# Start-up loads given a semaphore per transfer; first layer norm and the xv0 residual split rescheduled between VectorE and GpSimd

A Trainium2 kernel in raw Bass, reviewed for correctness before it was run.

## The reference

~~~python
import math
import jax, jax.numpy as jnp
from jax import lax
import numpy as np
D_MODEL = 1024
BATCH = 1
SEQ = 512
DEPTH = 1
MEM_LEN = 256
HEAD_DIM = 64
A_HEADS = 8
A_KV_HEADS = 2
A_HALF_WIN = 128
B_HEADS = 8
B_BRANCHES = ((128, 1), (512, 4), (2048, 16))
MIX_WIDTH = (A_HEADS + B_HEADS) * HEAD_DIM
IN_SIZES = (A_HEADS * HEAD_DIM, A_KV_HEADS * HEAD_DIM, A_KV_HEADS * HEAD_DIM,
            B_HEADS * HEAD_DIM, B_HEADS * HEAD_DIM, B_HEADS * HEAD_DIM)
N_BUCKETS = 32
MAX_DISTANCE = 1024
X_HEADS = 4
X_HEAD_DIM = D_MODEL // X_HEADS
N_GROUPS = 4
EXPERTS_PER_GROUP = 8
TOP_K = 2
D_EXPERT = 512
ALPHA = (2.0 * DEPTH) ** 0.25
BETA = (8.0 * DEPTH) ** -0.25
LN_EPS = 1e-5
NEG = -1e30
kernel_name = "hybrid_dilated_window_moe_encoder"
def layer_norm(x, g, b):
    xf = x.astype(jnp.float32)
    mu = jnp.mean(xf, -1, keepdims=True)
    var = jnp.mean(jnp.square(xf - mu), -1, keepdims=True)
    return ((xf - mu) * lax.rsqrt(var + LN_EPS) * g.astype(jnp.float32) + b.astype(jnp.float32)).astype(x.dtype)
def rms_norm(x, g):
    xf = x.astype(jnp.float32)
    return (xf * lax.rsqrt(jnp.mean(jnp.square(xf), -1, keepdims=True) + LN_EPS) * g.astype(jnp.float32)).astype(x.dtype)
def t5_bucket(rel):
    nb = N_BUCKETS // 2
    max_exact = nb // 2
    ret = (rel > 0).astype(np.int32) * nb
    n = np.abs(rel)
    n_safe = np.maximum(n, 1).astype(np.float64)
    large = max_exact + (np.log(n_safe / max_exact) / np.log(MAX_DISTANCE / max_exact)
                         * (nb - max_exact)).astype(np.int32)
    large = np.minimum(large, nb - 1)
    return (ret + np.where(n < max_exact, n, large)).astype(np.int32)
def banded_attention(q, k, v, half, dil, rel_bias, sink=None):
    B, S, H, Dh = q.shape
    Hk = k.shape[2]
    G = H // Hk
    n = S // dil
    nb = -(-n // half)
    n_pad = nb * half
    def to_sub(t):
        h = t.shape[2]
        t = t.reshape(B, n, dil, h, Dh).transpose(0, 2, 1, 3, 4)
        return t.reshape(B * dil, n, h, Dh)
    qs, ks, vs = to_sub(q), to_sub(k), to_sub(v)
    qs = jnp.pad(qs, ((0, 0), (0, n_pad - n), (0, 0), (0, 0)))
    kpad = ((0, 0), (half, n_pad - n + half), (0, 0), (0, 0))
    ks = jnp.pad(ks, kpad)
    vs = jnp.pad(vs, kpad)
    qb = qs.reshape(B * dil, nb, half, Hk, G, Dh)
    kb = ks.reshape(B * dil, nb + 2, half, Hk, Dh)
    vb = vs.reshape(B * dil, nb + 2, half, Hk, Dh)
    kw = jnp.concatenate([kb[:, :-2], kb[:, 1:-1], kb[:, 2:]], axis=2)
    vw = jnp.concatenate([vb[:, :-2], vb[:, 1:-1], vb[:, 2:]], axis=2)
    scores = jnp.einsum('bnqhgd,bnchd->bnhgqc', qb, kw,
                        preferred_element_type=jnp.float32) * (Dh ** -0.5)
    rel_sub = np.arange(3 * half)[None, :] - half - np.arange(half)[:, None]
    band = np.abs(rel_sub) <= half
    key_pos = np.arange(nb)[:, None] * half - half + np.arange(3 * half)[None, :]
    key_ok = (key_pos >= 0) & (key_pos < n)
    mask = band[None] & key_ok[:, None, :]
    bias = rel_bias[t5_bucket(dil * rel_sub)].astype(jnp.float32)
    bias = bias.reshape(half, 3 * half, Hk, G).transpose(2, 3, 0, 1)
    logits = jnp.where(mask[None, :, None, None], scores + bias[None, None], NEG)
    if sink is not None:
        sink_col = jnp.broadcast_to(sink.astype(jnp.float32).reshape(1, 1, Hk, G, 1, 1),
                                    logits.shape[:-1] + (1,))
        lse = jax.nn.logsumexp(jnp.concatenate([logits, sink_col], -1), axis=-1)
    else:
        lse = jax.nn.logsumexp(logits, axis=-1)
    p = jnp.exp(logits - lse[..., None])
    o = jnp.einsum('bnhgqc,bnchd->bnqhgd', p.astype(v.dtype), vw)
    o = o.reshape(B * dil, n_pad, H, Dh)[:, :n].reshape(B, dil, n, H, Dh)
    o = o.transpose(0, 2, 1, 3, 4).reshape(B, S, H, Dh)
    lse = lse.transpose(0, 1, 4, 2, 3).reshape(B * dil, n_pad, H)[:, :n]
    lse = lse.reshape(B, dil, n, H).transpose(0, 2, 1, 3).reshape(B, S, H)
    return o, lse
def hybrid_mixer(h, w_in, rel_bias, sink_a, norm_a_g, norm_b_g, w_out):
    B, S, _ = h.shape
    proj = h @ w_in
    splits = [int(s) for s in np.cumsum(IN_SIZES)[:-1]]
    qa, ka, va, qb, kb, vb = jnp.split(proj, splits, axis=-1)
    qa = qa.reshape(B, S, A_HEADS, HEAD_DIM)
    ka = ka.reshape(B, S, A_KV_HEADS, HEAD_DIM)
    va = va.reshape(B, S, A_KV_HEADS, HEAD_DIM)
    qb = qb.reshape(B, S, B_HEADS, HEAD_DIM)
    kb = kb.reshape(B, S, B_HEADS, HEAD_DIM)
    vb = vb.reshape(B, S, B_HEADS, HEAD_DIM)
    oa, _ = banded_attention(qa, ka, va, A_HALF_WIN, 1, rel_bias[:, :A_HEADS], sink_a)
    outs, lses = [], []
    for win, dil in B_BRANCHES:
        o, l = banded_attention(qb, kb, vb, (win // 2) // dil, dil, rel_bias[:, A_HEADS:])
        outs.append(o)
        lses.append(l)
    wts = jax.nn.softmax(jnp.stack(lses), axis=0)
    ob = jnp.sum(wts[..., None] * jnp.stack(outs).astype(jnp.float32), axis=0).astype(h.dtype)
    ya = rms_norm(oa.reshape(B, S, A_HEADS * HEAD_DIM), norm_a_g)
    yb = rms_norm(ob.reshape(B, S, B_HEADS * HEAD_DIM), norm_b_g)
    return jnp.concatenate([ya, yb], axis=-1) @ w_out
def memory_cross_attention(h, mem, wq, wkv, wo):
    B, S, _ = h.shape
    M = mem.shape[1]
    q = (h @ wq).reshape(B, S, X_HEADS, X_HEAD_DIM)
    k, v = jnp.split(mem @ wkv, 2, axis=-1)
    k = k.reshape(B, M, X_HEADS, X_HEAD_DIM)
    v = v.reshape(B, M, X_HEADS, X_HEAD_DIM)
    s = jnp.einsum('bshd,bmhd->bhsm', q, k, preferred_element_type=jnp.float32) * (X_HEAD_DIM ** -0.5)
    p = jax.nn.softmax(s, axis=-1)
    o = jnp.einsum('bhsm,bmhd->bshd', p.astype(v.dtype), v).reshape(B, S, D_MODEL)
    return o @ wo
def hierarchical_moe(h, w_group, b_group, w_router, b_router, w_gate, w_up, w_down):
    B, S, D = h.shape
    xt = h.reshape(B * S, D)
    T = xt.shape[0]
    g_logits = (xt @ w_group).astype(jnp.float32) + b_group.astype(jnp.float32)
    g_prob = jax.nn.softmax(g_logits, axis=-1)
    _, g_idx = lax.top_k(g_logits, 1)
    g_p = jnp.take_along_axis(g_prob, g_idx, axis=-1)
    e_logits = ((xt @ w_router).astype(jnp.float32) + b_router.astype(jnp.float32))
    e_logits = e_logits.reshape(T, N_GROUPS, EXPERTS_PER_GROUP)
    e_sel = jnp.take_along_axis(e_logits, g_idx[:, :, None], axis=1)[:, 0]
    top_v, top_i = lax.top_k(e_sel, TOP_K)
    top_w = jax.nn.softmax(top_v, axis=-1)
    e_gate = jnp.sum(jax.nn.one_hot(top_i, EXPERTS_PER_GROUP, dtype=jnp.float32) * top_w[..., None], axis=1)
    gate = jax.nn.one_hot(g_idx[:, 0], N_GROUPS, dtype=jnp.float32)[:, :, None] * (g_p[:, :, None] * e_gate[:, None, :])
    y = jnp.zeros((T, D), jnp.float32)
    for g in range(N_GROUPS):
        for e in range(EXPERTS_PER_GROUP):
            hid = jax.nn.silu(xt @ w_gate[g, e]) * (xt @ w_up[g, e])
            y = y + ((gate[:, g, e:e + 1].astype(hid.dtype) * hid) @ w_down[g, e]).astype(jnp.float32)
    return y.astype(h.dtype).reshape(B, S, D)
def setup_inputs(seed: int = 0) -> dict:
    key = jax.random.key(seed)
    ks = jax.random.split(key, 32)
    f32 = jnp.float32
    L, D = DEPTH, D_MODEL
    nrm = lambda k, shape, scale: jax.random.normal(k, shape, f32) * scale
    gain = lambda k, shape: 1.0 + 0.02 * jax.random.normal(k, shape, f32)
    col_scale = np.concatenate([np.full(s, BETA if i in (2, 5) else 1.0, np.float32)
                                for i, s in enumerate(IN_SIZES)])
    xkv_scale = np.concatenate([np.ones(D, np.float32), np.full(D, BETA, np.float32)])
    return {
        "x": jax.random.normal(ks[0], (BATCH, SEQ, D), f32),
        "mem": jax.random.normal(ks[1], (BATCH, MEM_LEN, D), f32),
        "ln_in_g": gain(ks[2], (D,)),
        "ln_in_b": nrm(ks[3], (D,), 0.02),
        "w_in": nrm(ks[4], (L, D, sum(IN_SIZES)), D ** -0.5) * jnp.asarray(col_scale),
        "rel_bias": nrm(ks[5], (N_BUCKETS, A_HEADS + B_HEADS), 0.5),
        "sink_a": nrm(ks[6], (L, A_HEADS), 0.5),
        "norm_a_g": gain(ks[7], (L, A_HEADS * HEAD_DIM)),
        "norm_b_g": gain(ks[8], (L, B_HEADS * HEAD_DIM)),
        "w_out": nrm(ks[9], (L, MIX_WIDTH, D), MIX_WIDTH ** -0.5 * BETA),
        "ln1_g": gain(ks[10], (L, D)),
        "ln1_b": nrm(ks[11], (L, D), 0.02),
        "xq": nrm(ks[12], (L, D, D), D ** -0.5),
        "xkv": nrm(ks[13], (L, D, 2 * D), D ** -0.5) * jnp.asarray(xkv_scale),
        "xo": nrm(ks[14], (L, D, D), D ** -0.5 * BETA),
        "ln2_g": gain(ks[15], (L, D)),
        "ln2_b": nrm(ks[16], (L, D), 0.02),
        "w_group": nrm(ks[17], (L, D, N_GROUPS), D ** -0.5),
        "b_group": nrm(ks[18], (L, N_GROUPS), 0.01),
        "w_router": nrm(ks[19], (L, D, N_GROUPS * EXPERTS_PER_GROUP), D ** -0.5),
        "b_router": nrm(ks[20], (L, N_GROUPS * EXPERTS_PER_GROUP), 0.01),
        "w_gate": nrm(ks[21], (L, N_GROUPS, EXPERTS_PER_GROUP, D, D_EXPERT), D ** -0.5 * BETA),
        "w_up": nrm(ks[22], (L, N_GROUPS, EXPERTS_PER_GROUP, D, D_EXPERT), D ** -0.5 * BETA),
        "w_down": nrm(ks[23], (L, N_GROUPS, EXPERTS_PER_GROUP, D_EXPERT, D), D_EXPERT ** -0.5 * BETA),
        "ln3_g": gain(ks[24], (L, D)),
        "ln3_b": nrm(ks[25], (L, D), 0.02),
    }
def reference(x, mem, ln_in_g, ln_in_b, w_in, rel_bias, sink_a, norm_a_g, norm_b_g, w_out,
              ln1_g, ln1_b, xq, xkv, xo, ln2_g, ln2_b, w_group, b_group, w_router, b_router,
              w_gate, w_up, w_down, ln3_g, ln3_b):
    h = layer_norm(x, ln_in_g, ln_in_b)
    for l in range(DEPTH):
        mix = hybrid_mixer(h, w_in[l], rel_bias, sink_a[l], norm_a_g[l], norm_b_g[l], w_out[l])
        h = layer_norm(ALPHA * h + mix, ln1_g[l], ln1_b[l])
        xa = memory_cross_attention(h, mem, xq[l], xkv[l], xo[l])
        h = layer_norm(ALPHA * h + xa, ln2_g[l], ln2_b[l])
        ff = hierarchical_moe(h, w_group[l], b_group[l], w_router[l], b_router[l],
                              w_gate[l], w_up[l], w_down[l])
        h = layer_norm(ALPHA * h + ff, ln3_g[l], ln3_b[l])
    return h
_drawn_inputs = setup_inputs
def setup_inputs(seed=0):
    import zlib
    import numpy as np
    out = dict(_drawn_inputs(seed))
    spreads = {}
    factors = {'sink_a': 8.0,
     'norm_a_g': 8.0,
     'norm_b_g': 21.417,
     'ln1_g': 2.797,
     'ln1_b': 2.748,
     'ln2_g': 2.786,
     'ln2_b': 2.78,
     'b_group': 8.0,
     'b_router': 25.195,
     'ln3_g': 8.239,
     'ln3_b': 8.016}
    for name, (base, spread) in spreads.items():
        noise = np.random.default_rng([zlib.crc32(name.encode()), seed]).standard_normal(out[name].shape)
        drawn = base * np.exp(spread * noise) if base else spread * noise
        out[name] = __import__('jax').numpy.asarray(drawn.astype(out[name].dtype))
    for name, factor in factors.items():
        out[name] = (out[name] * factor).astype(out[name].dtype)
    return out
~~~

## The kernel before

This version failed with a semaphore race:

~~~text
SemaphoreRace: PE (I-2755) waits for semaphore $100 mem_in >= 16, which can be met by SP (I-60) (incremented it to 16) and also by SP (I-61) (incremented it to 32): on hardware the wait may pass after either.
~~~

Parts that the change does not touch are left out, as marked.

~~~python
from contextlib import ExitStack
import concourse.bass as bass
from concourse import mybir
F32 = mybir.dt.float32
F32R = mybir.dt.float32r
BF16 = mybir.dt.bfloat16
I32 = mybir.dt.int32
U32 = mybir.dt.uint32
ALU = mybir.AluOpType
ACT = mybir.ActivationFunctionType
AX = mybir.AxisListType.X
P = 128
D = 1024
KC = D // P
SEQ = 512
NT = SEQ // P
MEM = 256
MT = MEM // P
HD = 64
XH, XD = 4, 256
NG, EG = 4, 8
NE = NG * EG
FE = 512
FC = FE // P
NR = NG + NE
ALPHA = 2.0 ** 0.25
EPS = 1e-5
BIG = 1e30
HALF = 64
UNIT = 4096
LEVELS = SEQ // P
COLS = (LEVELS + 1) * NE
OOB = 4096
TZW = 896
TZ0 = 384
PLAN = [("memT", 4, "BB", None), ("bias", 2, "DD", None), ("xk", 8, "AD", None), ("xv", 4, "AD", None),
        ("hT", 8, "BB", None), ("qa", 4, "AD", None), ("ka", 1, "A", None), ("va", 1, "D", None), ("qb", 4, "AD", None),
        ("kb", 4, "AD", None), ("vb", 4, "AD", None), ("yT", 4, "BB", (4, 5, 4, 5)), ("yT", 4, "BB", (6, 7, 4, 5)),
        ("mix", 7, "DD", None), ("h1T", 4, "BB", (4, 5, 6, 7)), ("mix", 1, "DD", None), ("h1T", 4, "BB", (4, 5, 6, 7)),
        ("xq", 4, "AD", None), ("xq", 4, "AD", (4, 5, 6, 7)), ("xo", 7, "DD", None), ("h2T", 4, "AD", (5, 6, 7, 5)),
        ("xo", 1, "DD", None), ("h2T", 4, "AD", None)]
JOBS, EVAC, BANK, _ring = {}, "", [], 0
for _name, _n, _engines, _banks in PLAN:
    for _i in range(_n):
        JOBS.setdefault(_name, []).append(len(EVAC))
        EVAC += _engines[_i % 2]
        BANK.append(_banks[_i] if _banks else _ring % 4)
        _ring += not _banks
def job_of(name, i):
    return JOBS[name][i]
def evacs(engine, job):
    return sum(letter in (engine, "B") for letter in EVAC[:job + 1])
SLABS = ["xk0", "xk1", "xv0", "xv1", "qa", "kava", "qb", "kb", "vb", "wo0", "wo1", "xq0", "xq1", "xo0", "xo1"]
LAST = dict(xk0=job_of("xk", 3), xk1=job_of("xk", 7), xv0=job_of("xv", 1), xv1=job_of("xv", 3), qa=job_of("qa", 3),
            kava=job_of("va", 0), qb=job_of("qb", 3), kb=job_of("kb", 3), vb=job_of("vb", 3), wo0=job_of("mix", 3),
            wo1=job_of("mix", 7), xq0=job_of("xq", 3), xq1=job_of("xq", 7), xo0=job_of("xo", 3), xo1=job_of("xo", 7))
LOADS = {"xk0": 4}
STAGES = 3
PIECES = 4
POOL_SLABS = ["xv0", "xv1", "xq0", "xo1"]
PAIRS = [("A", j) for j in range(4)] + [("B", j) for j in range(4)]
def head_of(pair, hb):
    group, j = PAIRS[pair]
    return 2 * j + hb + (8 if group == "B" else 0)
def keys_of(pair, tile):
    if PAIRS[pair][0] == "B":
        return list(range(NT))
    return [k for k in (tile - 1, tile, tile + 1) if 0 <= k < NT]
def build(nc, x, mem, ln_in_g, ln_in_b, w_in, rel_bias, sink_a, norm_a_g, norm_b_g, w_out, ln1_g, ln1_b,
          xq, xkv, xo, ln2_g, ln2_b, w_group, b_group, w_router, b_router, w_gate, w_up, w_down,
          ln3_g, ln3_b, bucket_onehot, band_mask, out):
    h2_dram = nc.dram_tensor("h2_dram", (SEQ, D), F32, kind="Internal").ap()
    y_dram = nc.dram_tensor("y_dram", (2 * SEQ, D), F32, kind="Internal").ap()
    bias_dram = nc.dram_tensor("bias_dram", (16, 1024), F32, kind="Internal").ap()
    wk = lambda w, a, b: w[0, :, a:b].rearrange("(k p) n -> p k n", p=P)
    slab_src = {"xk0": wk(xkv, 0, 512), "xk1": wk(xkv, 512, 1024), "xv0": wk(xkv, 1024, 1536),
                "xv1": wk(xkv, 1536, 2048), "qa": wk(w_in, 0, 512), "kava": wk(w_in, 512, 768),
                "qb": wk(w_in, 768, 1280), "kb": wk(w_in, 1280, 1792), "vb": wk(w_in, 1792, 2304),
                "wo0": wk(w_out, 0, 512), "wo1": wk(w_out, 512, 1024), "xq0": wk(xq, 0, 512),
                "xq1": wk(xq, 512, 1024), "xo0": wk(xo, 0, 512), "xo1": wk(xo, 512, 1024)}
    gate_src = w_gate.rearrange("a g e (k p) n -> (a g e) p k n", p=P)
    up_src = w_up.rearrange("a g e (k p) n -> (a g e) p k n", p=P)
    down_src = w_down.rearrange("a g e (k p) n -> (a g e) p k n", p=P)
    with ExitStack() as ctx:
        def sb(name, shape, dt=F32):
            return ctx.enter_context(nc.sbuf_tensor(name, shape, dt))
        def sem(name):
            return ctx.enter_context(nc.semaphore(name))
        PS = ctx.enter_context(nc.psum_tensor("PS", [P, 8, 512], F32))
# ... lines 90 to 92 left out
        Q = sb("Q", [P, 9216])
        def parts(name, start, floats):
            return nc.alloc_sbuf_tensor_at(name, [P, floats], F32R, offset=arena + 4 * start, align_bytes=32)
        unit = lambda u: units[:, u * UNIT:(u + 1) * UNIT]
        slab = lambda s: unit(SLABS.index(s) % STAGES).rearrange("p (k n) -> p k n", k=KC)
        w_lo = parts("w_lo", 0, STAGES * UNIT)
        w_hi = parts("w_hi", STAGES * UNIT, 2 * UNIT)
        slab_lo = lambda i: w_lo[:, (i % STAGES) * UNIT:(i % STAGES + 1) * UNIT].rearrange("p (k n) -> p k n", k=KC)
        slab_hi = lambda i: w_hi[:, (i % 2) * UNIT:(i % 2 + 1) * UNIT].rearrange("p (k n) -> p k n", k=KC)
        aT_lo = parts("aT_lo", 5 * UNIT, UNIT)[:, :].rearrange("p (k s) -> p k s", k=KC)
# ... lines 103 to 105 left out
        H = sb("H", [P, NT, D])
        aT_hi = parts("aT_hi", 6 * UNIT, 4096)[:, :].rearrange("p (k s) -> p k s", k=KC)
        h2T = R2[:, :].rearrange("p (k s) -> p k s", k=KC)
        Y = R2[:, :].rearrange("p (t f) -> p t f", t=NT)
        comb = R2[:, :].rearrange("p (b r f) -> p b r f", b=2, r=2)
        in_q = lambda name, start, floats: parts(name, 6 * UNIT + 4096 + start, floats)[:, :].rearrange("p (k s) -> p k s", k=KC)
        memR = Q[:, 0:2048].rearrange("p (t f) -> p t f", t=MT)
        memT_hi = in_q("memT_hi", 2048, 2048)
        memT_lo = in_q("memT_lo", 4096, 2048)
# ... lines 115 to 122 left out
        XKV = sb("XKV", [P, 4096])
        xkT = XKV[:, 0:2048].rearrange("p (k s) -> p k s", k=KC)
        xv = XKV[:, 2048:4096].rearrange("p (t f) -> p t f", t=MT)
        lnG = sb("lnG", [P, D])
        kaT = lambda g: Q[:, 2048:2560] if g == 0 else lnG[:, 0:512]
        lnB = sb("lnB", [P, D])
        XW = sb("XW", [P, 3072])
# ... lines 130 to 133 left out
        xprob = lambda h: (XW[:, 0:1024] if h % 2 == 0 else lnG[:, :]).rearrange("p (t m) -> p t m", t=NT)
        xprobT = XW[:, 1024:3072].rearrange("p (b m s) -> p b m s", b=2, m=MT)
        ident = sb("ident", [P, P])
        relb = sb("relb", [32, 16])
# ... lines 138 to 168 left out
        tmp = XW[:, 1584:1712].rearrange("p (t c) -> p t c", t=NT)
        first = XW[:, 1712:1840].rearrange("p (t c) -> p t c", t=NT)
        second = XW[:, 1840:1968].rearrange("p (t c) -> p t c", t=NT)
        small = XW[:, 1968:2016].rearrange("p (n t) -> p n t", t=NT)
        countJ = XW[0:1, 2048:2048 + COLS].bitcast(I32)
        n_pairs = XW[0:1, 2210:2211].bitcast(I32)
        lev = XW[0:1, 2212:2216]
        chosen = XW[:, 2240:2304].bitcast(BF16).rearrange("p (t c) -> p t c", t=NT)
        gatew = sb("gatew", [P, NT, 2])
        router_w = sb("router_w", [P, KC, NR])
        router_b = sb("router_b", [P, NR])
        iota_e = sb("iota_e", [P, NE])
        iota_s = sb("iota_s", [P, P], BF16)
        before = sb("before", [P, P], BF16)
        ones = sb("ones", [P, P], BF16)
        numbers = sb("numbers", [P, NT, 3], BF16)
        idxf = sb("idxf", [P, 5])
        gidx = sb("gidx", [P, 2], U32)
        sidx = sb("sidx", [P, 2], U32)
        sidx_next = sb("sidx_next", [P, 2])
        mem_in, small_in, gain_in, table_in = map(sem, ["mem_in", "small_in", "gain_in", "table_in"])
        x_in = [sem(f"x_in{t}") for t in range(NT)]
        lng_in = [sem(f"lng_in{i}") for i in range(4)]
        slab_in = [sem(f"slab_in{i}") for i in range(STAGES)]
        hi_ok, lo_dve, lo_pool = map(sem, ["hi_ok", "lo_dve", "lo_pool"])
        ident_ok = sem("ident_ok")
        consts_ok = sem("consts_ok")
        job_done = sem("job_done")
        evac_act = sem("evac_act")
        evac_dve = sem("evac_dve")
        bias_out = sem("bias_out")
        toep_a_in = sem("toep_a_in")
        toep_b_in = [sem(f"toep_b_in{i}") for i in range(4)]
        var_ok, rstd_ok, h_ok = map(sem, ["var_ok", "rstd_ok", "h_ok"])
        s_done, l_done, e_done, t_done, pv_done = map(sem, ["s_done", "l_done", "e_done", "t_done", "pv_done"])
        pt_act, pt_dve = map(sem, ["pt_act", "pt_dve"])
        sinkd_ok, sinke_ok, y_ok = map(sem, ["sinkd_ok", "sinke_ok", "y_ok"])
        ssq_ok, rms_ok, yn_ok = map(sem, ["ssq_ok", "rms_ok", "yn_ok"])
        xs_done, xm_done, xe_done, xp_done, xt_done = map(sem, ["xs_done", "xm_done", "xe_done", "xp_done", "xt_done"])
        xpt_act, xpt_dve, xpv_done, xo_act, xo_dve = map(sem, ["xpt_act", "xpt_dve", "xpv_done", "xo_act", "xo_dve"])
        dve_chain, pool_chain, act_chain = map(sem, ["dve_chain", "pool_chain", "act_chain"])
        out_done = sem("out_done")
        router_in = sem("router_in")
        gate_in = [sem(f"gate_in{u}") for u in range(2)]
        up_in = [sem(f"up_in{u}") for u in range(2)]
        down_in = [sem(f"down_in{u}") for u in range(2)]
        h2_out = sem("h2_out")
        logits_done, gexp_in, gexp_ok, chosen_ok, pos_done, table_ok = map(
            sem, ["logits_done", "gexp_in", "gexp_ok", "chosen_ok", "pos_done", "table_ok"])
        pick_ok, idxmm_done, idx_ok, sidx_ok = map(sem, ["pick_ok", "idxmm_done", "idx_ok", "sidx_ok"])
        row_in = [sem(f"row_in{u}") for u in range(2)]
        row_out = [sem(f"row_out{u}") for u in range(2)]
        xt2_done, xgt_act, xgt_dve, ht_done, hidt_ok = map(sem, ["xt2_done", "xgt_act", "xgt_dve", "ht_done", "hidt_ok"])
        gu_done, silu_ok, hid_ok, down_done, ya_ok, yd_ok = (
            [sem(f"{name}{s}") for s in range(2)]
            for name in ("gu_done", "silu_ok", "hid_ok", "down_done", "ya_ok", "yd_ok"))
        dve_loop, alpha_ok, comb_used, pool_turn = map(sem, ["dve_loop", "alpha_ok", "comb_used", "pool_turn"])
        comb_in = [sem(f"comb_in{u}") for u in range(2)]
        block = ctx.enter_context(nc.Block())
        def waits_evac(eng, job):
            eng.wait_ge(evac_act, evacs("A", job))
            eng.wait_ge(evac_dve, evacs("D", job))
        def first_pair(p):
            return isinstance(p, int) and p == 0
        def col_of(p, u):
            return slice(2 * p + u, 2 * p + u + 1) if isinstance(p, int) else bass.ds(p * 2 + u, 1)
        def flipped(ap):
            return ap.rearrange("p (t s) -> p t s", s=P)[:, :, ::-1]
        def tiles(ap):
            return ap.rearrange("p (t s) -> p t s", s=P)
        def piece(ap, s, c):
            n = KC // PIECES
            return ap[:, n * c:n * c + n, 0:256 if s == "kava" else 512]
        def landings(s):
            i = SLABS.index(s)
            return 16 * sum(LOADS.get(x, 1) for x in SLABS[i % STAGES:i + 1:STAGES])
        def lo_written(eng, name, pieces=PIECES):
            mine = [x for x in SLABS if (x in POOL_SLABS) == (name in POOL_SLABS)]
            eng.wait_ge(lo_pool if name in POOL_SLABS else lo_dve, PIECES * mine.index(name) + pieces)
        def half_tile(ap, i, backwards=False):
            t, half = (i % 4, i // 4) if backwards else (i // 2, i % 2)
            ap = ap[:, 4 * half:4 * half + 4, P * t:P * t + P]
            return ap[:, :, ::-1] if backwards else ap
        @block.sync
        def _(sp):
            for t in range(MT):
                sp.dma_start(memR[:, t, :], mem[0, P * t:P * t + P, :]).then_inc(mem_in, 16)
            def load_slab(s):
                i = SLABS.index(s)
                if i >= STAGES:
                    sp.wait_ge(job_done, LAST[SLABS[i - STAGES]] + 1)
                if s == "xq0":
                    sp.wait_ge(pv_done, 64)
                if s == "kava":
                    sp.dma_start(slab(s)[:, :, 0:256], slab_src[s]).then_inc(slab_in[i % STAGES], 16)
                elif s in LOADS:
                    for c in range(LOADS[s]):
                        sp.dma_start(piece(slab(s), s, c), piece(slab_src[s], s, c)).then_inc(slab_in[i % STAGES], 16)
                else:
                    sp.dma_start(slab(s), slab_src[s]).then_inc(slab_in[i % STAGES], 16)
            load_slab("xk0")
            load_slab("xk1")
            for t in range(NT):
                sp.dma_start(H[:, t, :], x[0, P * t:P * t + P, :]).then_inc(x_in[t], 16)
            sp.dma_start(lnG[:, :], ln_in_g.rearrange("(a f) -> a f", a=1).partition_broadcast(P)).then_inc(lng_in[0], 16)
            sp.dma_start(lnB[:, :], ln_in_b.rearrange("(a f) -> a f", a=1).partition_broadcast(P)).then_inc(lng_in[0], 16)
            load_slab("xv0")
            sp.wait_ge(evac_dve, evacs("D", job_of("bias", 1)))
            sp.dma_start(bias_dram, biasrow).then_inc(bias_out, 16)
            sp.wait_ge(bias_out, 16)
            sp.dma_start(XW[:, :].rearrange("p (h w) -> p h w", h=8),
                         bass.AP(bias_dram.tensor, 1 + TZ0 - P, [[1, P], [1024, 8], [1, 3 * P]])).then_inc(toep_a_in, 16)
            sp.dma_start(nsink[:, :], sink_a.partition_broadcast(P)).then_inc(small_in, 16)
            for s in SLABS[3:11]:
                load_slab(s)
                if s == "qa":
                    for g, gain in enumerate((norm_a_g, norm_b_g)):
                        sp.dma_start(gains[:, 4 * g:4 * g + 4], gain[0].rearrange("(k p) -> p k", p=P),
                                     allow_slow_non_contiguous=True).then_inc(gain_in, 16)
            sp.wait_ge(job_done, job_of("vb", 3) + 1)
            for q in range(8):
# ... lines 290 to 292 left out
                sp.dma_start(toep_b(q % 4), src).then_inc(toep_b_in[q % 4], 16)
            for s in SLABS[11:15]:
                load_slab(s)
            sp.wait_ge(job_done, LAST["xq1"] + 1)
# ... lines 297 to 299 left out
            sp.dma_start(up_w(1), up_src[1]).then_inc(up_in[1], 16)
            sp.wait_ge(job_done, LAST["xo1"] + 1)
            sp.dma_start(down_w(0), down_src[0]).then_inc(down_in[0], 16)
            sp.dma_start(gate_w(1), gate_src[1]).then_inc(gate_in[1], 16)
# ... lines 304 to 333 left out
        def _(pool):
# ... lines 335 to 343 left out
            nc.gpsimd.iota(iota_e[:, :], [[1, NE]], base=0, channel_multiplier=0, allow_small_or_imprecise_dtypes=True)
            nc.gpsimd.iota(iota_s[:, :], [[1, P]], base=0, channel_multiplier=0, allow_small_or_imprecise_dtypes=True)
            nc.gpsimd.memset(numbers[:, :, 0:1], 1.0)
            nc.gpsimd.iota(numbers[:, :, 1:2], [[0, NT]], base=0, channel_multiplier=1, allow_small_or_imprecise_dtypes=True)
            nc.gpsimd.iota(numbers[:, :, 2:3], [[1, NT]], base=0, channel_multiplier=0, allow_small_or_imprecise_dtypes=True)
            link(nc.gpsimd.memset(ones[:, :], 1.0))
            nc.gpsimd.affine_select(out=before[:, :], in_=ones[:, :], compare_op=ALU.is_gt, fill=0.0, base=0,
                                    pattern=[[1, P]], channel_multiplier=-1).then_inc(consts_ok, 1)
            pool.wait_ge(consts_ok, 1)
            def layer_rstd(n):
                t = n % NT
                pool.wait_ge(var_ok, n + 1)
                link(nc.gpsimd.tensor_scalar(rstd[:, t:t + 1], meanvar[:, t, 1:2], EPS, None, ALU.add))
                nc.gpsimd.tensor_tensor(rstd[:, t:t + 1], rstd[:, t:t + 1], half_neg[:, 0:1], ALU.pow).then_inc(rstd_ok, 1)
            def split_lo(name):
                i = SLABS.index(name)
                for c in range(PIECES):
                    pool.wait_ge(hi_ok, PIECES * i + c + 1)
                    nc.gpsimd.tensor_tensor(piece(slab_lo(i), name, c), piece(slab(name), name, c),
                                            piece(slab_hi(i), name, c).bitcast(F32), ALU.subtract).then_inc(lo_pool, 1)
            layer_rstd(0)
            layer_rstd(1)
            split_lo("xv0")
            layer_rstd(2)
            layer_rstd(3)
            split_lo("xv1")
            for g in range(2):
                pool.wait_ge(ssq_ok, NT * (g + 1))
                part = slice(NT * g, NT * g + NT)
                link(nc.gpsimd.tensor_scalar(rms[:, part], ssq[:, part], 1.0 / 512, EPS, ALU.mult, ALU.add))
                nc.gpsimd.tensor_tensor(rms[:, part], rms[:, part], half_neg[:, part], ALU.pow).then_inc(rms_ok, 1)
            for n in range(NT, 3 * NT):
                if n == NT:
                    split_lo("xq0")
                if n == 2 * NT:
                    split_lo("xo1")
                layer_rstd(n)
            def gather(u, rows):
                pool.indirect_dma_start(xg(u)[0:rows], None, h2_dram, bass.IndirectOffsetOnAxis(gidx[0:rows, u:u + 1], 0),
                                        bounds_check=SEQ - 1, oob_is_err=False).then_inc(row_in[u], 16)
            def scatter(u, rows):
                pool.indirect_dma_start(y_dram, bass.IndirectOffsetOnAxis(sidx[0:rows, u:u + 1], 0), yrow(u)[0:rows], None,
                                        bounds_check=2 * SEQ - 1, oob_is_err=False).then_inc(row_out[u], 16)
            pool.wait_ge(table_ok, 1)
            pairs = pool.value_load(n_pairs, min_val=NE // 2, max_val=NE // 2 * LEVELS)
# ... lines 389 to 418 left out
                pool.wait_ge(row_in[u], pairs * 16 + 16)
            pool.sem_inc(pool_turn, 1)
            for n in range(3 * NT, 4 * NT):
                layer_rstd(n)
        @block.scalar
        def _(act):
            act.dma_start(relb[:, :], rel_bias).then_inc(table_in, 16)
            act.dma_start(onehot, bucket_onehot).then_inc(table_in, 16)
            act.dma_start(maskrow, band_mask).then_inc(table_in, 16)
            def load_norm(i, g, b):
                act.wait_ge(h_ok, NT * i)
                act.dma_start(lnG[:, :], g.partition_broadcast(P)).then_inc(lng_in[i], 16)
                act.dma_start(lnB[:, :], b.partition_broadcast(P)).then_inc(lng_in[i], 16)
            def job_copy(job, dst, src, scale=1.0):
                act.wait_ge(job_done, job + 1)
                nc.scalar.activation(dst, src, ACT.Copy, scale=scale).then_inc(evac_act, 1)
            def my_jobs(name):
                return [i for i, job in enumerate(JOBS[name]) if EVAC[job] == "A"]
            def split_hi(name):
                i = SLABS.index(name)
                if name not in LOADS:
                    act.wait_ge(slab_in[i % STAGES], landings(name))
                if i >= 2:
                    act.wait_ge(job_done, LAST[SLABS[i - 2]] + 1)
                for c in range(PIECES):
                    if name in LOADS:
                        act.wait_ge(slab_in[i % STAGES], 16 * (c + 1))
                    if name in ("wo0", "wo1"):
                        for k in range(2 * c, 2 * c + 2):
                            last = nc.scalar.activation(slab_hi(i)[:, k, :], slab(name)[:, k, :], ACT.Copy,
                                                        scale=gains[:, k:k + 1])
                    else:
                        last = nc.scalar.activation(piece(slab_hi(i), name, c), piece(slab(name), name, c), ACT.Copy)
                    last.then_inc(hi_ok, 1)
            def tile_hi(name, i, dst, backwards=False):
                job = job_of(name, i)
                act.wait_ge(job_done, job + 1)
                nc.scalar.activation(half_tile(dst, i, backwards), PS[:, BANK[job], :].rearrange("p (c s) -> p c s", c=4),
                                     ACT.Copy).then_inc(evac_act, 1)
            for i in range(4):
                tile_hi("memT", i, memT_hi)
            split_hi("xk0")
            for i in my_jobs("xk"):
                job_copy(job_of("xk", i), xkT[:, i, :], PS[:, BANK[job_of("xk", i)], 0:MEM])
                if i % 4 == 0:
                    split_hi(("xk1", "xv0")[i // 4])
            for i in my_jobs("xv"):
                job_copy(job_of("xv", i), xv[:, i % 2, 512 * (i // 2):512 * (i // 2) + 512], PS[:, BANK[job_of("xv", i)], :])
                split_hi(("xv1", "qa")[i // 2])
            for i in range(8):
                tile_hi("hT", i, aT_hi)
# ... lines 470 to 484 left out
            for i in my_jobs("kb"):
                job_copy(job_of("kb", i), kbT[:, i, :], PS[:, BANK[job_of("kb", i)], :])
                if i == 0:
                    split_hi("vb")
            act.wait_ge(gain_in, 32)
            for i in my_jobs("vb"):
                job_copy(job_of("vb", i), vb[:, i, :], PS[:, BANK[job_of("vb", i)], :])
# ... lines 492 to 526 left out
            split_hi("wo1")
            split_hi("xq0")
            for i in range(8):
                tile_hi("h1T", i, aT_hi)
# ... lines 531 to 564 left out
            o_copy(XH - 1)
            split_hi("xo1")
            load_norm(2, ln2_g, ln2_b)
            act.dma_start(router_w[:, :, 0:NG], w_group[0].rearrange("(k p) n -> p k n", p=P)).then_inc(router_in, 16)
# ... lines 569 to 584 left out
            def visits(p):
                for u in range(2):
# ... lines 587 to 600 left out
                    nc.scalar.activation(xgT(1 - u)[:, 0:4, :], PS[:, 2, :].rearrange("p (c s) -> p c s", c=4),
                                         ACT.Copy).then_inc(xgt_act, 1)
                    if not first_pair(p):
                        act.wait_ge(row_out[u], p * 16)
                    y_left(0)
# ... lines 606 to 613 left out
        def _(dve):
# ... lines 615 to 619 left out
            def my_jobs(name):
                return [i for i, job in enumerate(JOBS[name]) if EVAC[job] == "D"]
            def job_copy(job, dst, src, scale=1.0):
                dve.wait_ge(job_done, job + 1)
                if scale == 1.0:
                    nc.vector.tensor_copy(dst, src).then_inc(evac_dve, 1)
                else:
                    nc.vector.tensor_scalar(dst, src, scale, None, ALU.mult).then_inc(evac_dve, 1)
            def norm_stats(n):
                t = n % NT
                if n < NT:
# ... lines 631 to 634 left out
                nc.vector.bn_aggr(meanvar[:, t, :], stats[:, t, :, :].rearrange("p c s -> p (c s)")).then_inc(var_ok, 1)
            def norm_apply(n):
                t = n % NT
                dve.wait_ge(var_ok, n + 1)
# ... lines 639 to 642 left out
                nc.vector.scalar_tensor_tensor(H[:, t, :], H[:, t, :], rstd[:, t:t + 1], lnB[:, :],
                                               ALU.mult, ALU.add).then_inc(h_ok, 1)
            def split_lo(name):
                i = SLABS.index(name)
                for c in range(PIECES):
                    dve.wait_ge(hi_ok, PIECES * i + c + 1)
                    if name in ("wo0", "wo1"):
                        for k in range(2 * c, 2 * c + 2):
                            last = nc.vector.scalar_tensor_tensor(slab_lo(i)[:, k, :], slab(name)[:, k, :], gains[:, k:k + 1],
                                                                  slab_hi(i)[:, k, :].bitcast(F32), ALU.mult, ALU.subtract)
                    else:
                        last = nc.vector.tensor_tensor(piece(slab_lo(i), name, c), piece(slab(name), name, c),
                                                       piece(slab_hi(i), name, c).bitcast(F32), ALU.subtract)
                    last.then_inc(lo_dve, 1)
            def tile_lo(name, i, hi, lo, backwards=False):
                job = job_of(name, i)
                dve.wait_ge(job_done, job + 1)
                dve.wait_ge(evac_act, evacs("A", job))
                nc.vector.tensor_tensor(half_tile(lo, i, backwards), PS[:, BANK[job], :].rearrange("p (c s) -> p c s", c=4),
                                        half_tile(hi, i, backwards).bitcast(F32), ALU.subtract).then_inc(evac_dve, 1)
            for i in range(4):
                tile_lo("memT", i, memT_hi, memT_lo)
            split_lo("xk0")
            dve.wait_ge(table_in, 48)
            for i in range(2):
                job = job_of("bias", i)
                dve.wait_ge(job_done, job + 1)
                nc.vector.scalar_tensor_tensor(biasrow[:, 512 * i:512 * i + 512], PS[0:16, BANK[job], :], -1.0,
                                               maskrow[:, 512 * i:512 * i + 512], ALU.mult, ALU.add).then_inc(evac_dve, 1)
            for i in my_jobs("xk"):
                job_copy(job_of("xk", i), xkT[:, i, :], PS[:, BANK[job_of("xk", i)], 0:MEM])
                if i == 1:
                    split_lo("xk1")
                if i >= 5:
                    norm_stats((i - 5) // 2)
                    norm_apply((i - 5) // 2)
            for i in my_jobs("xv"):
                job_copy(job_of("xv", i), xv[:, i % 2, 512 * (i // 2):512 * (i // 2) + 512], PS[:, BANK[job_of("xv", i)], :])
                norm_stats(2 + i // 2)
                norm_apply(2 + i // 2)
            split_lo("qa")
            dve.wait_ge(small_in, 16)
            link(nc.vector.tensor_scalar(nsink[:, :], nsink[:, :], -1.0, None, ALU.mult))
            for i in range(8):
                tile_lo("hT", i, aT_hi, aT_lo)
            for i in my_jobs("qa"):
                job_copy(job_of("qa", i), flipped(qaT[:, i, :]), tiles(PS[:, BANK[job_of("qa", i)], :]), -HD ** -0.5)
                if i == 1:
                    split_lo("kava")
            split_lo("qb")
            job_copy(job_of("va", 0), va.rearrange("p t f -> p (t f)"), PS[:, BANK[job_of("va", 0)], :])
            for i in my_jobs("qb"):
                job_copy(job_of("qb", i), flipped(qbT[:, i, :]), tiles(PS[:, BANK[job_of("qb", i)], :]), -HD ** -0.5)
                if i == 1:
                    split_lo("kb")
            for i in my_jobs("kb"):
                job_copy(job_of("kb", i), kbT[:, i, :], PS[:, BANK[job_of("kb", i)], :])
                if i == 1:
                    split_lo("vb")
            for i in my_jobs("vb"):
                job_copy(job_of("vb", i), vb[:, i, :], PS[:, BANK[job_of("vb", i)], :])
                if i == 1:
                    split_lo("wo0")
            for m in range(34):
                if m < 32:
# ... lines 708 to 765 left out
            for i in range(4, 8):
                tile_lo("yT", i, yT_hi, yT_lo, backwards=True)
            split_lo("wo1")
            def residual(name, i, norm):
                job, hf, t = job_of(name, i), i // 4, i % 4
# ... lines 771 to 774 left out
                if hf:
                    dve.wait_ge(evac_dve, evacs("D", job))
                    norm_stats(NT * norm + t)
                    norm_apply(NT * norm + t)
            for i in range(7):
                residual("mix", i, 1)
# ... lines 781 to 787 left out
            q_copy(1)
            split_lo("xq1")
            q_copy(3)
            def o_copy(h):
# ... lines 792 to 817 left out
            q_copy(7)
            split_lo("xo0")
            for h in range(XH):
                if h + 2 < XH:
# ... lines 822 to 913 left out
            def visits(p):
                for u in range(2):
# ... lines 916 to 920 left out
                    n = dve.value_load(countJ[:, col_of(p, u)], min_val=0, max_val=SEQ)
                    if not first_pair(p):
                        dve.wait_ge(row_out[u], p * 16)
                    nc.vector.tensor_copy(sidx[:, u:u + 1], sidx_next[:, u:u + 1]).then_inc(sidx_ok, 1)
# ... lines 925 to 957 left out
            for t in range(NT):
# ... lines 959 to 961 left out
                dve.wait_ge(comb_used, t + 1)
                norm_stats(3 * NT + t)
                norm_apply(3 * NT + t)
        @block.tensor
        def _(pe):
            def free(job):
                before = [j for j in range(job) if BANK[j] == BANK[job]]
                if before and EVAC[before[-1]] == "A":
                    pe.wait_ge(evac_act, evacs("A", before[-1]))
                elif before:
                    pe.wait_ge(evac_dve, evacs("D", before[-1]))
            def transposes(job, src, width=4):
# ... lines 974 to 976 left out
            def product(dst, lhs, rhs, first_of=None, chunks=(0, KC)):
                for k in range(*chunks):
                    if first_of and k % (KC // PIECES) == 0:
                        lo_written(pe, first_of, k * PIECES // KC + 1)
                    (l_hi, l_lo), (r_hi, r_lo) = lhs(k), rhs(k)
                    nc.tensor.matmul(dst, l_hi, r_hi, start=(k == 0), stop=False)
                    nc.tensor.matmul(dst, l_hi, r_lo, start=False, stop=False)
                    last = nc.tensor.matmul(dst, l_lo, r_hi, start=False, stop=(k == KC - 1))
                return last
            def weight_columns(name, c):
                i, cols = SLABS.index(name), slice(P * c, P * c + P)
                return lambda k: (slab_hi(i)[:, k, cols], slab_lo(i)[:, k, cols])
            def weight_rows(name, cols=slice(0, 512)):
                i = SLABS.index(name)
                return lambda k: (slab_hi(i)[:, k, cols], slab_lo(i)[:, k, cols])
            def act_columns(hi, lo, t):
                return lambda k: (hi[:, k, P * t:P * t + P], lo[:, k, P * t:P * t + P])
            def act_rows(hi, lo, cols=slice(None)):
                return lambda k: (hi[:, k, cols], lo[:, k, cols])
            pe.wait_ge(ident_ok, 1)
            for i in range(4):
                pe.wait_ge(mem_in, 16 * (i // 2 + 1))
                transposes(job_of("memT", i), memR[:, i // 2, 512 * (i % 2):512 * (i % 2) + 512])
            pe.wait_ge(table_in, 48)
            for i in range(2):
                job = job_of("bias", i)
                free(job)
                nc.tensor.matmul(PS[0:16, BANK[job], :], relb[:, :], onehot[:, 512 * i:512 * i + 512], start=True,
                                 stop=True).then_inc(job_done, 1)
            waits_evac(pe, job_of("memT", 3))
            for i in range(4):
                free(job_of("xk", i))
            for c in range(PIECES):
                for i in range(4):
                    last = product(PS[:, BANK[job_of("xk", i)], 0:MEM], weight_columns("xk0", i), act_rows(memT_hi, memT_lo),
                                   "xk0", (2 * c, 2 * c + 2))
                    if c == PIECES - 1:
                        last.then_inc(job_done, 1)
            for i in range(4, 8):
                name = f"xk{i // 4}"
                free(job_of("xk", i))
                product(PS[:, BANK[job_of("xk", i)], 0:MEM], weight_columns(name, i % 4), act_rows(memT_hi, memT_lo),
# ... lines 1019 to 1123 left out
            for half in range(2):
                cols = slice(256 * half, 256 * half + 256)
                for i in range(4):
                    job = job_of("xq", i)
                    if half == 0:
                        free(job)
                    last = product(PS[:, BANK[job], cols], weight_columns("xq0", i), act_rows(aT_hi, aT_lo, cols), "xq0")
                    if half:
                        last.then_inc(job_done, 1)
# ... lines 1133 to 1147 left out
            def xvalues(h):
                pe.wait_ge(xpt_act, h + 1)
                pe.wait_ge(xpt_dve, h + 1)
                for c in range(2):
                    if h:
                        pe.wait_ge(xo_dve, 2 * (h - 1) + c + 1)
                    for mt in range(MT):
                        last = nc.tensor.matmul(PS[:, 6 + c, :], xv[:, mt, XD * h + P * c:XD * h + P * c + P],
                                                xprobT[:, h % 2, mt, :], start=(mt == 0), stop=(mt == MT - 1))
                    last.then_inc(xpv_done, 1)
            def turn_x(h):
                pe.wait_ge(xp_done, 4 * h + 4)
                if h:
                    pe.wait_ge(xpt_act, h)
                    pe.wait_ge(xpt_dve, h)
                for mt in range(MT):
                    for i in range(NT):
                        last = nc.tensor.transpose(PS[:, 4 + mt, P * i:P * i + P],
# ... lines 1166 to 1189 left out
            for i in range(4, 7):
                dense_out("xo", i, "xo1", yT_hi, aT_lo)
            def router(t):
                waits_evac(pe, job_of("h2T", 2 * t + 1))
# ... lines 1194 to 1197 left out
            for i in range(4):
                transpose_h("h2T", i, 2)
            dense_out("xo", 7, "xo1", yT_hi, aT_lo)
            pe.wait_ge(router_in, 64)
            router(0)
# ... lines 1203 to 1235 left out
            def visits(p):
                for u in range(2):
# ... lines 1238 to 1275 left out
                    for s in range(2):
                        if u or not first_pair(p):
                            pe.wait_ge(ya_ok[s], p * 2 + u)
                            pe.wait_ge(yd_ok[s], p * 2 + u)
# ... lines 1280 to 1287 left out
def shape_tables():
# ... lines 1289 to 1297 left out
    mask = np.concatenate([np.tile(a, (8, 1)), np.tile(b, (8, 1))]).astype(np.float32)
    return onehot, mask
_INS = ["x", "mem", "ln_in_g", "ln_in_b", "w_in", "rel_bias", "sink_a", "norm_a_g", "norm_b_g", "w_out", "ln1_g",
        "ln1_b", "xq", "xkv", "xo", "ln2_g", "ln2_b", "w_group", "b_group", "w_router", "b_router", "w_gate", "w_up",
        "w_down", "ln3_g", "ln3_b"]
def kernel(**inputs):
# ... lines 1304 to 1309 left out
    args = [nc.dram_tensor(n, a.shape, mybir.dt.from_np(a.dtype), kind="ExternalInput").ap() for n, a in arrays.items()]
    out = nc.dram_tensor("out_dram", (1, SEQ, D), F32, kind="ExternalOutput").ap()
    build(nc, *args, out)
    result = run_bass_kernel_spmd(nc, [arrays], core_ids=[0])
    return result.results[0]["out_dram"]
~~~

## The change

The two loads of `mem` and the four piecewise loads of slab `xk0` each get their own semaphore, so that a wait names exactly one transfer. The slab-stage semaphores then count only whole-slab loads, and `landings` follows. The input layer norm takes all four tiles' statistics at once on VectorE, so GpSimd can compute every rstd early. The low-part split of `xv0` moves from GpSimd to VectorE, leaving GpSimd free to reach `xv1` sooner.

~~~diff
--- before.py
+++ after.py
@@ -53,12 +53,11 @@
 SLABS = ["xk0", "xk1", "xv0", "xv1", "qa", "kava", "qb", "kb", "vb", "wo0", "wo1", "xq0", "xq1", "xo0", "xo1"]
 LAST = dict(xk0=job_of("xk", 3), xk1=job_of("xk", 7), xv0=job_of("xv", 1), xv1=job_of("xv", 3), qa=job_of("qa", 3),
             kava=job_of("va", 0), qb=job_of("qb", 3), kb=job_of("kb", 3), vb=job_of("vb", 3), wo0=job_of("mix", 3),
             wo1=job_of("mix", 7), xq0=job_of("xq", 3), xq1=job_of("xq", 7), xo0=job_of("xo", 3), xo1=job_of("xo", 7))
-LOADS = {"xk0": 4}
 STAGES = 3
 PIECES = 4
-POOL_SLABS = ["xv0", "xv1", "xq0", "xo1"]
+POOL_SLABS = ["xv1", "xq0", "xo1"]
 PAIRS = [("A", j) for j in range(4)] + [("B", j) for j in range(4)]
 def head_of(pair, hb):
     group, j = PAIRS[pair]
     return 2 * j + hb + (8 if group == "B" else 0)
@@ -185,12 +184,14 @@
         idxf = sb("idxf", [P, 5])
         gidx = sb("gidx", [P, 2], U32)
         sidx = sb("sidx", [P, 2], U32)
         sidx_next = sb("sidx_next", [P, 2])
-        mem_in, small_in, gain_in, table_in = map(sem, ["mem_in", "small_in", "gain_in", "table_in"])
+        small_in, gain_in, table_in = map(sem, ["small_in", "gain_in", "table_in"])
+        mem_in = [sem(f"mem_in{t}") for t in range(MT)]
         x_in = [sem(f"x_in{t}") for t in range(NT)]
         lng_in = [sem(f"lng_in{i}") for i in range(4)]
         slab_in = [sem(f"slab_in{i}") for i in range(STAGES)]
+        first_in = [sem(f"first_in{c}") for c in range(PIECES)]
         hi_ok, lo_dve, lo_pool = map(sem, ["hi_ok", "lo_dve", "lo_pool"])
         ident_ok = sem("ident_ok")
         consts_ok = sem("consts_ok")
         job_done = sem("job_done")
@@ -240,9 +241,9 @@
             n = KC // PIECES
             return ap[:, n * c:n * c + n, 0:256 if s == "kava" else 512]
         def landings(s):
             i = SLABS.index(s)
-            return 16 * sum(LOADS.get(x, 1) for x in SLABS[i % STAGES:i + 1:STAGES])
+            return 16 * (i // STAGES + (i % STAGES > 0))
         def lo_written(eng, name, pieces=PIECES):
             mine = [x for x in SLABS if (x in POOL_SLABS) == (name in POOL_SLABS)]
             eng.wait_ge(lo_pool if name in POOL_SLABS else lo_dve, PIECES * mine.index(name) + pieces)
         def half_tile(ap, i, backwards=False):
@@ -251,20 +252,20 @@
             return ap[:, :, ::-1] if backwards else ap
         @block.sync
         def _(sp):
             for t in range(MT):
-                sp.dma_start(memR[:, t, :], mem[0, P * t:P * t + P, :]).then_inc(mem_in, 16)
+                sp.dma_start(memR[:, t, :], mem[0, P * t:P * t + P, :]).then_inc(mem_in[t], 16)
             def load_slab(s):
                 i = SLABS.index(s)
                 if i >= STAGES:
                     sp.wait_ge(job_done, LAST[SLABS[i - STAGES]] + 1)
                 if s == "xq0":
                     sp.wait_ge(pv_done, 64)
                 if s == "kava":
                     sp.dma_start(slab(s)[:, :, 0:256], slab_src[s]).then_inc(slab_in[i % STAGES], 16)
-                elif s in LOADS:
-                    for c in range(LOADS[s]):
-                        sp.dma_start(piece(slab(s), s, c), piece(slab_src[s], s, c)).then_inc(slab_in[i % STAGES], 16)
+                elif i == 0:
+                    for c in range(PIECES):
+                        sp.dma_start(piece(slab(s), s, c), piece(slab_src[s], s, c)).then_inc(first_in[c], 16)
                 else:
                     sp.dma_start(slab(s), slab_src[s]).then_inc(slab_in[i % STAGES], 16)
             load_slab("xk0")
             load_slab("xk1")
@@ -360,13 +361,10 @@
                 for c in range(PIECES):
                     pool.wait_ge(hi_ok, PIECES * i + c + 1)
                     nc.gpsimd.tensor_tensor(piece(slab_lo(i), name, c), piece(slab(name), name, c),
                                             piece(slab_hi(i), name, c).bitcast(F32), ALU.subtract).then_inc(lo_pool, 1)
-            layer_rstd(0)
-            layer_rstd(1)
-            split_lo("xv0")
-            layer_rstd(2)
-            layer_rstd(3)
+            for n in range(NT):
+                layer_rstd(n)
             split_lo("xv1")
             for g in range(2):
                 pool.wait_ge(ssq_ok, NT * (g + 1))
                 part = slice(NT * g, NT * g + NT)
@@ -435,15 +433,15 @@
             def my_jobs(name):
                 return [i for i, job in enumerate(JOBS[name]) if EVAC[job] == "A"]
             def split_hi(name):
                 i = SLABS.index(name)
-                if name not in LOADS:
+                if i:
                     act.wait_ge(slab_in[i % STAGES], landings(name))
                 if i >= 2:
                     act.wait_ge(job_done, LAST[SLABS[i - 2]] + 1)
                 for c in range(PIECES):
-                    if name in LOADS:
-                        act.wait_ge(slab_in[i % STAGES], 16 * (c + 1))
+                    if i == 0:
+                        act.wait_ge(first_in[c], 16)
                     if name in ("wo0", "wo1"):
                         for k in range(2 * c, 2 * c + 2):
                             last = nc.scalar.activation(slab_hi(i)[:, k, :], slab(name)[:, k, :], ACT.Copy,
                                                         scale=gains[:, k:k + 1])
@@ -672,14 +670,18 @@
             for i in my_jobs("xk"):
                 job_copy(job_of("xk", i), xkT[:, i, :], PS[:, BANK[job_of("xk", i)], 0:MEM])
                 if i == 1:
                     split_lo("xk1")
-                if i >= 5:
-                    norm_stats((i - 5) // 2)
-                    norm_apply((i - 5) // 2)
+                if i == 3:
+                    for t in range(NT):
+                        norm_stats(t)
+                if i == 5:
+                    norm_apply(0)
+                    split_lo("xv0")
+                if i == 7:
+                    norm_apply(1)
             for i in my_jobs("xv"):
                 job_copy(job_of("xv", i), xv[:, i % 2, 512 * (i // 2):512 * (i // 2) + 512], PS[:, BANK[job_of("xv", i)], :])
-                norm_stats(2 + i // 2)
                 norm_apply(2 + i // 2)
             split_lo("qa")
             dve.wait_ge(small_in, 16)
             link(nc.vector.tensor_scalar(nsink[:, :], nsink[:, :], -1.0, None, ALU.mult))
@@ -994,9 +996,9 @@
             def act_rows(hi, lo, cols=slice(None)):
                 return lambda k: (hi[:, k, cols], lo[:, k, cols])
             pe.wait_ge(ident_ok, 1)
             for i in range(4):
-                pe.wait_ge(mem_in, 16 * (i // 2 + 1))
+                pe.wait_ge(mem_in[i // 2], 16)
                 transposes(job_of("memT", i), memR[:, i // 2, 512 * (i % 2):512 * (i % 2) + 512])
             pe.wait_ge(table_in, 48)
             for i in range(2):
                 job = job_of("bias", i)
~~~

## The check

The check is the build for the chip, then a run in the instruction-level simulator with its race detector on. The run must end, and the outputs must be finite and agree with the reference within bounds. The ways it can end:

A. it passes
B. a data race: two accesses to the same memory (SBUF, PSUM or DRAM) that nothing orders, a PSUM bank conflict among them
C. a semaphore race: a wait that different increments can meet, or an increment or clear that is not ordered with a wait and can change what the wait sees
D. deadlock or hang: instructions wait on each other for ever, whether the build finds the cycle, the simulator stops, or the run times out
E. NaN or inf turns up in an output or on the way
F. wrong values: finite, but they differ from the reference by more than the check allows
G. a read of memory that was never written or still holds another tile's data, or an access out of bounds
H. the build refuses the kernel: no space, an operand or instruction that the hardware rules do not allow, or a check of the builder such as low-precision accumulation
I. the chip stops the program with an error

## The review, before the run

**Load semaphores (the reported failure).** `mem_in[t]` now receives one DMA. PE waits `pe.wait_ge(mem_in[i // 2], 16)`, so i=0,1 use tile 0 and i=2,3 use tile 1. The `xk0` pieces had the same defect, with four DMAs on one semaphore and partial waits. They now use `first_in[c]`, one DMA each, with `act.wait_ge(first_in[c], 16)`.

**`slab_in` counts.** `xk0` (index 0) no longer increments `slab_in[0]`.
- Stage 0 sees xv1, qb, wo0, xq1. `16 * (i // STAGES + (i % STAGES > 0))` gives 16, 32, 48, 64 for i=3, 6, 9, 12.
- Stage 1 gives 16 for xk1 and 32 for qa; stage 2 gives 16 for xv0 and 32 for kava.
- Two loads on one stage cannot overlap. The later one waits `job_done` for `LAST[SLABS[i - STAGES]]`, and PE finishes that job only after ACT has passed its wait and the split is done.
- `if i:` skips the stage wait only for `xk0`.

**`lo_dve` / `lo_pool` numbering.** `lo_written` indexes by SLABS order within each engine's set.
- VectorE's calls run xk0, xk1, xv0, qa, kava, qb, kb, vb, wo0, wo1, xq1, xo0, which is SLABS order without the GpSimd slabs. For xv0, PE waits for 9 to 12.
- GpSimd's calls run xv1, xq0, xo1, giving 4, 8, 12.
- `hi_ok` stays in full SLABS order on ACT.

**Deadlock around the moved split.** VectorE handles xk jobs 1, 3, 5, 7.
- After job 3 it runs four `norm_stats`. These need only `x_in[t]`, which SP issues with no blocking wait before them.
- After job 5, `norm_apply(0)` needs `rstd_ok`. GpSimd supplies it once `var_ok` is 1, and `var_ok` is already heading to 4.
- `split_lo("xv0")` needs `hi_ok` 9 to 12. ACT produces them after copying xk4, given the xv0 load and the last xk0 job, and neither depends on VectorE progress after job 5.
- PE's xk6 and xk7 reuse banks 0 and 1 after xk2 (ACT) and xk3 (VectorE). Both are evacuated before the new work, so job 7 arrives.
- xv jobs 0 and 1 reuse banks 2 and 3 after xk4 and xk5, already copied by then.
- xv1 on GpSimd needs `var_ok` 4, given after job 3, and `hi_ok` 13 to 16, given after ACT copies xv job 0. No cycle.

**Buffer reuse.** The xv0 low part goes to `slab_lo(2)`. kava's load into that stage waits for `LAST["xv0"]`, and PE gets there only after `lo_dve` for xv0. `slab_hi(2)` is refilled by qa after the same job. Changing the writing engine leaves both chains intact.

**Layer norm data.** `stats[:, t]`, `meanvar[:, t]` and `rstd[:, t:t + 1]` are indexed by tile, so four outstanding tiles do not overwrite each other. `norm_apply(n)` keeps its `var_ok` wait, and `var_ok`, `rstd_ok` and `h_ok` still advance in n order, each from one engine. Tiles 0, 1, 2, 3 are each applied once, before `hT` is evacuated.

**PSUM.** The four interleaved xk0 groups use banks 2, 3, 0, 1, each behind `free`. The PSUM page says `first_mm` clears bits only in its own bank and quadrants, so the groups cannot erase each other. The order of evacuation increments is unchanged.

**Resources, dtypes, numerics.** Five semaphores are added, about 109 named in all. The old message puts the first at $100, so the range stays below 256. There is no new SBUF. The VectorE split form is the one already used for xk0 and xk1, with the same arithmetic.

**Least trusted.** The earlier run stopped at one of PE's first waits, so later shared-semaphore DMAs such as `toep_b_in`, `row_in` and `comb_in` may be unproven. The visible waits for `table_in` 48, `gain_in` 32 and `router_in` 64 are for full totals. Some bodies are not shown, and a leftover use of `LOADS` or scalar `mem_in` there would stop the build.

Chances: A 80%, B 4%, C 6%, D 3%, E 0.5%, F 3%, G 1%, H 2%, I 0.5%.

Forecast: A

## The result

The version passed the check.

## Why

**Start-up loads.** The earlier run settles the first risk. With both `mem` loads incrementing one semaphore, PE's wait for 16 could be met by either SP load (I-60 or I-61), and the tool refused it. Now each load has `mem_in[t]`, with one increment of 16, and each PE wait on it, `pe.wait_ge(mem_in[i // 2], 16)`, is for that full 16.

The four `xk0` pieces had the same form: 16, 32, 48 and 64 on `slab_in[0]` with partial waits. That those would also have been reported is not run. `first_in[c]` removes the form there too.

**Stage counts.** Once `xk0` leaves `slab_in[0]`, stage 0 carries `xv1`, `qb`, `wo0` and `xq1`. The new `landings` gives them 16, 32, 48 and 64. Stage 1 starts with `xk1` and ends with `xo0` (i=13) at 80, its fifth load.

A formula that still counted `xk0` as one load would ask 32 for `xv1`, while only 16 had arrived. The next stage-0 load, `qb`, comes in SP's order after a wait for the last `xv1` job, and that job needs ACT's `xv1` split. ACT, SP and PE would stop there (not run).

**Split numbering.** `lo_written` takes a slab's place within its engine's set. VectorE's calls follow `SLABS` order with `xv0` third, so PE's counts for it on `lo_dve` are 9 to 12. GpSimd keeps `xv1`, `xq0` and `xo1`, ending at 4, 8 and 12.

If `POOL_SLABS` still held `"xv0"`, PE's waits for `xv0` would have been for 1 to 4 on `lo_pool`, counts that GpSimd's `xv1` pieces alone could supply. Those pieces need ACT's `xv1` split, which follows its copy of xv job 0, a job that itself needs `xv0`, so progress would have stopped there (not run).

**Moved split.** VectorE overwrites no high part and reads none too early: `dve.wait_ge(hi_ok, PIECES * i + c + 1)` orders each piece after ACT's copy. The split stands after the copy of xk job 5. ACT's `xv0` split follows its copy of xk job 4 and needs the last `xk0` job, xk job 3. Nothing in that chain waits for VectorE work placed after the split.

**Layer norm order.** This place matters most for progress.
- In the version before, VectorE's order was the copy of xv job 3, then `norm_stats(3)`.
- GpSimd's order was `layer_rstd(3)`, then `split_lo("xv1")`.
- Xv job 3 is made from slab `xv1` (`LAST` names it so) and needs that slab's low part.

So GpSimd's `var_ok` wait for 4 needed VectorE's statistics, VectorE's copy needed PE's job, and PE's job needed GpSimd's split. By the code that is a cycle. It was not run, because the semaphore race stopped the run first.

Taking all four statistics after xk job 3 breaks it. `var_ok` reaches 4 before any xv job, so GpSimd can finish the four rstd values and go on to `xv1`. Putting the last `norm_stats` back in the xv loop would restore the cycle.

Holding four tiles at once is safe because `meanvar[:, t, :]`, `stats[:, t, :, :]` and `rstd[:, t:t + 1]` are separate per tile. The applies still run 0 to 3.

**What is not settled.** One pass shows the whole combination holding. No run leaves out a single part, so the share of each is read from code. The PE lines for the xv jobs are among those left out. No timing is shown, so any gain in speed is open.

## On a chip

The Trainium skill, "DMA: Bandwidth & Descriptors", says a DMA's increment of 16 arrives in parts and that two DMAs in flight on one semaphore can satisfy a wait early; one semaphore per `mem` load and per `xk0` piece meets that for those six transfers. Nothing shown gives a chip run, so execution there and the speed of the new VectorE and GpSimd split are open.

## The review in hindsight

The forecast was right. The deciding steps were the two count checks, the `landings` values after `xk0` left stage 0 and the `lo_dve`/`lo_pool` numbering, together with the line "xv1 on GpSimd needs `var_ok` 4, given after job 3".

That last line closes the risk, but the review did not lay it beside the removed lines. Tracing `norm_stats(2 + i // 2)` in the old xv loop against `layer_rstd(3)` before `split_lo("xv1")` would have shown that the old order blocks itself. Some change to that order was therefore needed for progress, whatever it does for speed.

The deadlock section also took the `xv1` load as given. SP reaches it only after `sp.wait_ge(evac_dve, evacs("D", job_of("bias", 1)))`. VectorE does the bias jobs before all xk jobs, so the link is safe, but it was not traced.

The doubt about later shared semaphores was fair, since the earlier run had stopped early. The pass answers it for this run.

## What to carry to other kernels

When several DMAs in flight share a semaphore, a wait for a partial count names no particular transfer; give each its own semaphore, or wait for the full total of all that can be in flight on it. After moving an increment off a counter, recompute every later wait on it, slab by slab. After a tool error stops a run early, trace the code behind that point as unproven, including the order in which two engines serve each other's waits.
